# A change to a kernel

A Trainium2 kernel in Tile. Each change is traced through the code before it is run; then its result is given, and at the end why.

## The inputs

From the reference program:

~~~python
D_MODEL = 1024
BATCH = 1
SEQ = 1024
DEPTH = 1
GRID_W = 64
CTX_LEN = 256
ATT_HEADS = 16
ATT_KV_HEADS = 4
ATT_HEAD_DIM = 64
ATT_GROUP = ATT_HEADS // ATT_KV_HEADS
WINDOW = 128
ATT_BLOCK = 128
ROPE_BASE = 10000.0
ATT_SCALE = ATT_HEAD_DIM ** -0.5
ML_HEADS = 4
ML_QK_DIM = 128
ML_V_DIM = 256
ML_CHUNK = 128
D_FF = 2816
CONV_W = 3
EPS = 1e-6
NEG_INF = -1e30
ATT_Q_W = ATT_HEADS * ATT_HEAD_DIM
ATT_KV_W = ATT_KV_HEADS * ATT_HEAD_DIM
ML_QK_W = ML_HEADS * ML_QK_DIM
ML_V_W = ML_HEADS * ML_V_DIM
ML_GATE_W = 2 * 2 * ML_HEADS
IN_SPLITS = (ATT_Q_W, ATT_KV_W, ATT_KV_W, ML_QK_W, ML_QK_W, ML_V_W, ML_V_W, ML_GATE_W, D_MODEL, D_MODEL)
IN_W = ATT_Q_W + 2 * ATT_KV_W + 2 * ML_QK_W + 2 * ML_V_W + ML_GATE_W + 2 * D_MODEL
kernel_name = "hybrid_mlstm_swa_dit_layer"
_drawn_inputs = setup_inputs
def setup_inputs(seed: int = 0) -> dict:
    key = jax.random.key(seed)
    ks = jax.random.split(key, 24)
    f32 = jnp.float32
    def nrm(k, shape, scale):
        return jax.random.normal(k, shape, f32) * scale
    gate_offset = jnp.array([0.0, 3.0], f32).reshape(1, 1, 2, 1)
    return {
        "x": nrm(ks[0], (BATCH, SEQ, D_MODEL), 1.0),
        "c": nrm(ks[1], (BATCH, D_MODEL), 1.0),
        "ctx": nrm(ks[2], (BATCH, CTX_LEN, D_MODEL), 1.0),
        "c_ctx": nrm(ks[3], (D_MODEL,), 1.0),
        "w_mod": nrm(ks[4], (DEPTH, D_MODEL, 6 * D_MODEL), 0.5 * D_MODEL ** -0.5),
        "b_mod": nrm(ks[5], (DEPTH, 6 * D_MODEL), 0.02),
        "norm1_w": 1.0 + nrm(ks[6], (DEPTH, D_MODEL), 0.02),
        "w_in": nrm(ks[7], (DEPTH, D_MODEL, IN_W), D_MODEL ** -0.5),
        "q_norm_w": 1.0 + nrm(ks[8], (DEPTH, ATT_HEAD_DIM), 0.02),
        "k_norm_w": 1.0 + nrm(ks[9], (DEPTH, ATT_HEAD_DIM), 0.02),
        "attn_sink": nrm(ks[10], (DEPTH, ATT_HEADS), 0.5),
        "ml_gate_b": gate_offset + nrm(ks[11], (DEPTH, 2, 2, ML_HEADS), 0.3),
        "ml_norm_w": 1.0 + nrm(ks[12], (DEPTH, ML_V_W), 0.02),
        "w_branch_att": nrm(ks[13], (DEPTH, ATT_Q_W, D_MODEL), ATT_Q_W ** -0.5),
        "w_branch_ml": nrm(ks[14], (DEPTH, ML_V_W, D_MODEL), ML_V_W ** -0.5),
        "w_out": nrm(ks[15], (DEPTH, D_MODEL, D_MODEL), D_MODEL ** -0.5),
        "norm2_w": 1.0 + nrm(ks[16], (DEPTH, D_MODEL), 0.02),
        "w_up": nrm(ks[17], (DEPTH, D_MODEL, 2 * D_FF), D_MODEL ** -0.5),
        "conv_w": nrm(ks[18], (DEPTH, CONV_W, 2 * D_FF), CONV_W ** -0.5),
        "conv_b": nrm(ks[19], (DEPTH, 2 * D_FF), 0.02),
        "w_down": nrm(ks[20], (DEPTH, D_FF, D_MODEL), D_FF ** -0.5),
    }
def setup_inputs(seed=0):
    import zlib
    import numpy as np
    out = dict(_drawn_inputs(seed))
    spreads = {}
    factors = {'ctx': 4.151,
     'b_mod': 2.872,
     'norm1_w': 8.0,
     'q_norm_w': 8.0,
     'k_norm_w': 8.0,
     'attn_sink': 8.0,
     'ml_norm_w': 33.067,
     'norm2_w': 8.0,
     'conv_b': 8.0}
    for name, (base, spread) in spreads.items():
        noise = np.random.default_rng([zlib.crc32(name.encode()), seed]).standard_normal(out[name].shape)
        drawn = base * np.exp(spread * noise) if base else spread * noise
        out[name] = jnp.asarray(drawn.astype(out[name].dtype))
    for name, factor in factors.items():
        out[name] = (out[name] * factor).astype(out[name].dtype)
    return out
~~~

## The kernel

This version passes the check below. Parts that the changes do not touch are left out, as marked.

~~~python
import math
from contextlib import ExitStack
import concourse.bass as bass
import concourse.tile as tile
from concourse import mybir
from concourse._compat import with_exitstack
F32 = mybir.dt.float32
F32R = mybir.dt.float32r
AF = mybir.ActivationFunctionType
ALU = mybir.AluOpType
AX = mybir.AxisListType
PSUM = bass.MemoryType.PSUM
DRAM = bass.MemoryType.DRAM
P = 128
D = 1024
L = 1024
NCTX = 256
NT = NCTX + L
KT = D // P
NB = L // P
NCB = NCTX // P
NBLK = NT // P
HD = 64
NKV = 4
GRP = 4
MLH = 4
DQK = 128
DV = 256
DVA = 258
DFF = 2816
NFC = DFF // P
EPS = 1e-6
NEG = -1e30
class Ctx:
    pass
def copy_act(nc, out, in_, scale=1.0):
    return nc.scalar.activation(out, in_, AF.Copy, scale=scale)
def split_from(nc, hi, lo, src, eng="v"):
    h = copy_act(nc, hi, src)
    (nc.vector if eng == "v" else nc.gpsimd).tensor_tensor(lo, src, hi.bitcast(F32), op=ALU.subtract)
    return h
class Weights:
    def __init__(self, nc, tc, ctx, width, bufs, raw_bufs, name):
        self.nc = nc
        self.W = width
        self.name = name
        self.n = 0
        self.rp = ctx.enter_context(tc.tile_pool(name=f"{name}_raw", bufs=raw_bufs, reuse_waits="tile"))
        self.hp = ctx.enter_context(tc.tile_pool(name=f"{name}_h", bufs=bufs, reuse_waits="tile"))
        self.lp = ctx.enter_context(tc.tile_pool(name=f"{name}_l", bufs=bufs, reuse_waits="tile"))
    def pair(self, src, n, block=None):
# ... lines 52 to 54 left out
        if block is None:
            raw = self.rp.tile([P, 2, self.W], F32, tag="raw", name=f"{self.name}r{i}")[:, :, :n]
# ... lines 57 to 59 left out
        h = self.hp.tile([P, 2, self.W], F32R, tag="h", name=f"{self.name}h{i}")[:, :, :n]
        lo = self.lp.tile([P, 2, self.W], F32R, tag="l", name=f"{self.name}l{i}")[:, :, :n]
        split_from(nc, h, lo, raw)
        return h, lo
    def load(self, src, n, block=None):
        out = []
        for k2 in range(KT // 2):
            h, lo = self.pair(src[:, 2 * k2 : 2 * k2 + 2, :], n, block)
            for j in range(2):
                out.append((h[:, j], lo[:, j]))
        return out
def mm3(nc, ps, lhs, rhs, ls, rs, start=True, stop=True):
    n = len(lhs)
    for i in range(n):
        lh, ll = lhs[i]
        rh, rl = rhs[i]
        nc.tensor.matmul(ps, lh[:, ls], rh[:, rs], start=start and i == 0, stop=False)
        nc.tensor.matmul(ps, lh[:, ls], rl[:, rs], start=False, stop=False)
        nc.tensor.matmul(ps, ll[:, ls], rh[:, rs], start=False, stop=stop and i == n - 1)
def sl(a, n):
    return slice(a, a + n)
@with_exitstack
def layer_kernel(ctx: ExitStack, tc: tile.TileContext, A: dict, out: bass.AP, dbg=None):
    nc = tc.nc
    dbg = dbg or {}
    cp = ctx.enter_context(tc.tile_pool(name="cp", bufs=1, reuse_waits="tile"))
    dr = ctx.enter_context(tc.tile_pool(name="dr", bufs=1, space=DRAM, reuse_waits="tile"))
    ident = cp.tile([P, P], F32, name="ident")
    nc.sync.dma_start(ident, A["ident"])
    expo = cp.tile([P, 16], F32, name="expo")
    nc.gpsimd.memset(expo, -0.5)
    attT_d = dr.tile([D, L], F32, name="attT_d")
    mlT_d = dr.tile([D, L], F32, name="mlT_d")
    sga_d = dr.tile([D, L], F32, name="sga_d")
    sgm_d = dr.tile([D, L], F32, name="sgm_d")
    vecT = cp.tile([P, 256], F32, name="vecT")
    V_C, V_N1, V_N2, V_BM, V_CB, V_CW = 0, 16, 24, 32, 80, 124
    mods = cp.tile([P, 4, KT], F32, name="mods")
    m2 = cp.tile([P, 3, KT], F32, name="m2")
    g_d = [dr.tile([1, D], F32, name=f"g{i}_d") for i in range(2)]
    sil = cp.tile([P, KT, 2], F32, name="sil")
    psx = ExitStack()
    ps1 = psx.enter_context(tc.tile_pool(name="ps_mm", bufs=2, space=PSUM, reuse_waits="tile"))
    pst = psx.enter_context(tc.tile_pool(name="ps_tp", bufs=3, space=PSUM, reuse_waits="tile"))
    psx_s = ExitStack()
    pss = psx_s.enter_context(tc.tile_pool(name="ps_s", bufs=1, space=PSUM, reuse_waits="tile"))
    ph1 = ExitStack()
    hp = ph1.enter_context(tc.tile_pool(name="hTp", bufs=1, reuse_waits="tile"))
    hH = [hp.tile([P, L], F32R, name=f"hH{k}") for k in range(KT)]
    hL = [hp.tile([P, L], F32R, name=f"hL{k}") for k in range(KT)]
    hT = list(zip(hH, hL))
    gtile = hp.tile([P, NBLK, 16], F32, name="gtile")
    gb = hp.tile([P, 16], F32, name="gb")
    def mm_tile(name):
        return ps1.tile([P, 512], F32, tag="mm", name=name)
    def fl_tile(name):
        return ps1.tile([P, 512], F32, tag="fl", name=name, bufs=1)
    def tp_tile(name):
        return pst.tile([P, 512], F32, tag="tp", name=name)
    def s_tile(name):
        return pss.tile([P, 1024], F32, tag="s", name=name)
    kx_d = dr.tile([NCB, P, MLH * DQK], F32, name="kx_d")
    vx_d = dr.tile([NCB, P, MLH * DV], F32, name="vx_d")
    E = Ctx()
# ... lines 124 to 158 left out
def dump(nc, tc, src, dst):
    with tc.tile_pool(name="dump", bufs=2, reuse_waits="tile") as dp:
        for i in range(src.shape[0] // P):
            t = dp.tile([P, src.shape[1]], F32, tag="d", name=f"dump{i}")
            nc.sync.dma_start(t, src[i * P : (i + 1) * P])
            nc.sync.dma_start(dst[i * P : (i + 1) * P], t)
def mod_product(E, pool, n):
    nc, (i, k) = E.nc, divmod(n, KT)
    q, o = i // 2, i % 2 * 4
    if k == 0:
        E.macc = pool.tile([P, 512], F32, tag="macc", name=f"macc{i}", bufs=1)
        E.maccs[i] = E.macc
    w = pool.tile([P, 512], F32, tag="wmod", name=f"wmb{n}", bufs=1)
# ... lines 172 to 178 left out
def mod_row(E, pool, i, bank=None, row=None):
# ... lines 180 to 187 left out
    if i in (1, 7):
        pg = E.tp_tile(f"gT{q}") if bank is None else bank[:, P:]
        nc.tensor.transpose(pg[:KT, :P], E.m2[:, 0], E.ident)
        row = (pool.tile([P, 512], F32, tag="wmod", name=f"grow{q}", bufs=1) if row is None else row)[:KT, :P]
        nc.vector.tensor_copy(row, pg[:KT, :P])
        nc.sync.dma_start(E.g_d[q // 3].rearrange("o (k c) -> (o k) c", c=P), row)
def attention_setup(E, st):
    nc, tc, A = E.nc, E.tc, E.A
    ap = st.enter_context(tc.tile_pool(name="at1", bufs=1, reuse_waits="tile"))
    at = Ctx()
    maskA = ap.tile([P, 640], F32, name="maskA")
    mask7 = ap.tile([P, 512], F32, name="mask7")
    nsink = ap.tile([P, 16], F32, name="nsink")
    sink = ap.tile([P, 16], F32, name="sink")
    qw = ap.tile([P, 2, HD], F32, name="qw")
    TA = [ap.tile([P, NB, HD], F32, name=f"TA{i}") for i in range(2)]
    TB = [ap.tile([P, NB, HD], F32, name=f"TB{i}") for i in range(2)]
    def constants():
        nc.sync.dma_start(qw[:, 0], A["q_norm_w"].to_broadcast([P, HD]))
        nc.sync.dma_start(qw[:, 1], A["k_norm_w"].to_broadcast([P, HD]))
# ... lines 208 to 222 left out
    KcA = ap.tile([P, NKV, NCTX], F32R, name="KcA")
    KcB = ap.tile([P, NKV, NCTX], F32R, name="KcB")
    Vc = ap.tile([P, NCB, NKV, P], F32R, name="Vc")
    at.__dict__.update(maskA=maskA, mask7=mask7, nsink=nsink, sink=sink, qw=qw, TA=TA, TB=TB, KcA=KcA, KcB=KcB, Vc=Vc, constants=constants, tables=tables)
    return at
def stage_startup(E, at):
    nc, tc, A, ident, expo, vecT, mods = E.nc, E.tc, E.A, E.ident, E.expo, E.vecT, E.mods
    mm_tile, tp_tile, s_tile, wts = E.mm_tile, E.tp_tile, E.s_tile, E.wts
    H = KT // 2
    with ExitStack() as st:
        sp = st.enter_context(tc.tile_pool(name="st1", bufs=1, reuse_waits="tile"))
        wp = st.enter_context(tc.tile_pool(name="stw", bufs=2, reuse_waits="tile"))
        xp = st.enter_context(tc.tile_pool(name="stx", bufs=11, reuse_waits="tile"))
        def block(name):
            return xp.tile([P, D], F32, tag="x", name=name)
        rows = sp.tile([P, 2, P], F32, name="vrows")
# ... lines 239 to 247 left out
        ss = sp.tile([P, NBLK], F32, name="ss")
        rs = sp.tile([P, NBLK], F32, name="rs")
        def load(i):
            t = block(f"x{i}")
            src = A["ctx"][i * P : (i + 1) * P] if i < NCB else A["x"][(i - NCB) * P : (i - NCB + 1) * P]
            nc.sync.dma_start(t, src)
            return t
        def norm(i, t):
            junk = wp.tile([P, D], F32, tag="junk", name=f"xj{i}", bufs=1)
            nc.scalar.activation(junk, t, AF.Square, accum_out=ss[:, i : i + 1])
            nc.gpsimd.tensor_scalar(ss[:, i : i + 1], ss[:, i : i + 1], 1.0 / D, EPS, op0=ALU.mult, op1=ALU.add)
            nc.gpsimd.tensor_tensor(rs[:, i : i + 1], ss[:, i : i + 1], expo[:, 0:1], op=ALU.pow)
            nc.vector.tensor_scalar(t, t, rs[:, i : i + 1], None, op0=ALU.mult)
# ... lines 261 to 263 left out
        def modulation(i):
            mrow = sp.tile([P, 1024], F32, name=f"mrow{i}", tag="mrow")[:2]
# ... lines 266 to 276 left out
        def modulated(c, k, hi, lo, src, nm):
            w = hi.shape[1]
            f = sp.tile([P, 512], F32, tag="hf", name=f"hf{nm}", bufs=3)[:, :w]
            nc.scalar.activation(f, src, AF.Identity, bias=mods[:, 2 + c, k : k + 1], scale=mods[:, c, k : k + 1])
            split_from(nc, hi, lo, f)
        hc = [[sp.tile([P, NCTX], F32R, name=f"hc{x}{k}") for x in "HL"] for k in range(KT)]
        xc = []
        def turn_context(k2):
            pt = tp_tile(f"xct{k2}")
            for j in range(2):
                for c in range(NCB):
                    k = 2 * k2 + j
                    nc.tensor.transpose(
                        pt[:, (2 * j + c) * P : (2 * j + c + 1) * P], xc[c][:, k * P : (k + 1) * P], ident
                    )
            return pt
        def context(k2, pt):
            for j in range(2):
                k = 2 * k2 + j
                modulated(1, k, *hc[k], pt[:, j * NCTX : (j + 1) * NCTX], f"c{k}")
        for i in range(2):
            for k in range(KT):
                w = block(f"wm{i}_{k}")
                nc.sync.dma_start(w, A["w_modA"][i][:, k])
                for n in range(2):
                    nc.tensor.matmul(
                        pm[i][n], sil[:, k], w[:, n * 512 : (n + 1) * 512], start=k == 0, stop=k == KT - 1
                    )
                if i == 0 and k in (3, 4):
                    xc.append(load(k - 3))
            if i == 0:
# ... lines 308 to 318 left out
        def k_stack(kf, nh, name):
            w = nh * HD
            kk = wp.tile([P, 512], F32, tag="kk", name=f"kk{name}", bufs=1)
            kh = kk[:, : 2 * w].rearrange("p (h r d) -> p h r d", r=2, d=HD)
            kv = kf.rearrange("p (h d) -> p h d", d=HD)
            for r in range(2):
                copy_act(nc, kh[:, :, r].bitcast(F32R), kv)
            kl = wp.tile([P, 512], F32, tag="kl", name=f"kl{name}", bufs=1)
            kl4 = kl[:, : 2 * w].rearrange("p (h r d) -> p h r d", r=2, d=HD)
            for r in range(2):
                nc.vector.tensor_tensor(kl4[:, :, r].bitcast(F32R), kv, kh[:, :, r], op=ALU.subtract)
            return kk, kl
        def both(ps, w, n, ks):
            for k in ks:
                for c in range(NCB):
                    mm3(nc, ps[c][:, :n], hc[k : k + 2], w[k : k + 2], sl(c * P, P), sl(0, n), k == 0, k == KT - 2)
        X = {}
        def latent(t, k):
            pt = tp_tile(f"xt{t}_{k}")
            for c in range(4):
                nc.tensor.transpose(pt[:, c * P : (c + 1) * P], X[4 * t + c][:, k * P : (k + 1) * P], ident)
            hi, lo = E.hT[k]
            ts = sl(t * 512, 512)
            modulated(0, k, hi[:, ts], lo[:, ts], pt, f"{t}_{k}")
        pieces = [(t, k) for t in range(2) for k in range(KT)]
        def latents(n):
            for _ in range(min(n, len(pieces))):
                t, k = pieces.pop(0)
                if k == 0:
                    for c in range(4):
                        norm(NCB + 4 * t + c, X[4 * t + c])
                latent(t, k)
# ... lines 351 to 362 left out
        def context_keys():
            for c in range(NCB):
                ps = pkc[c]
                sq = wp.tile([P, 256], F32, tag="sq", name=f"sqc{c}", bufs=1)
                nc.scalar.activation(sq, ps[:, :256], AF.Square)
                rstd = wp.tile([P, 4], F32, tag="ssc", name=f"ssc{c}", bufs=2)
# ... lines 369 to 371 left out
                kf = wp.tile([P, 256], F32, tag="qf", name=f"kcf{c}", bufs=2)
# ... lines 373 to 383 left out
        cs = sp.tile([P, NB, HD], F32, name="cs")
        for i in range(4):
# ... lines 386 to 391 left out
            for k in range(0, KT, 2):
# ... lines 393 to 395 left out
                latents(1)
                if i == 1 and k < 4:
                    for c in range(2 * k, 2 * k + 4, 2):
                        X[4 + c // 2] = load(NCB + 4 + c // 2)
# ... lines 400 to 403 left out
            for c in range(NCB):
                ps = pcx[c]
                kvx = wp.tile([P, 388], F32, tag="kvx", name=f"kvx{i}_{c}", bufs=3)
# ... lines 407 to 416 left out
def stage_attention(E, st, at):
# ... lines 418 to 421 left out
    kp = st.enter_context(tc.tile_pool(name="atk", bufs=2, reuse_waits="tile"))
    wp = st.enter_context(tc.tile_pool(name="atw", bufs=2, reuse_waits="tile"))
    pp = st.enter_context(tc.tile_pool(name="atp", bufs=4, reuse_waits="tile"))
    fp = st.enter_context(tc.tile_pool(name="atf", bufs=2, reuse_waits="tile"))
    dp = st.enter_context(tc.tile_pool(name="atm", bufs=1, reuse_waits="tile"))
    G = {}
    S1, S2, S3, S4 = {}, {}, {}, {}
    def proj(g, b):
        if b == 0:
            G[g] = dict(
                w=wts.load(A["w_att0"] if g == 0 else A["w_att"][g - 1], 400 if g == 0 else 384),
                KA=kp.tile([P, L], F32R, tag="KA", name=f"KA{g}"),
                KB=kp.tile([P, L], F32R, tag="KB", name=f"KB{g}"),
                V=kp.tile([P, NB, P], F32R, tag="V", name=f"V{g}"),
# ... lines 436 to 442 left out
        V = G[g]["V"]
        copy_act(nc, V[:, b, 0:HD], ps[:, 320:384])
        nc.vector.tensor_tensor(V[:, b, HD:P], ps[:, 320:384], V[:, b, 0:HD].bitcast(F32), op=ALU.subtract)
        sq = wp.tile([P, 320], F32, tag="sq", name=f"sq{n}", bufs=1)
        nc.scalar.activation(sq, ps[:, :320], AF.Square)
        ss = wp.tile([P, 8], F32, tag="ss", name=f"ss{n}", bufs=6)
# ... lines 449 to 452 left out
        qf = wp.tile([P, 320], F32, tag="qf", name=f"qf{n}", bufs=2)
        t2 = wp.tile([P, 320], F32, tag="t2", name=f"t2{n}", bufs=2)
# ... lines 455 to 459 left out
            def tb(T, a, z):
                return T[:, b, None, a:z].to_broadcast([P, nh, z - a])
# ... lines 462 to 466 left out
    def stacks(g, b):
        n = f"{g}_{b}"
        qf, ss = S1.pop((g, b))
        kf = wp.tile([P, 2, HD], F32, tag="kf", name=f"kf{n}", bufs=2)
# ... lines 471 to 475 left out
        QT = wp.tile([P, 512], F32R, tag="QT", name=f"QT{n}", bufs=3)
# ... lines 477 to 487 left out
    def scores(g, b):
# ... lines 489 to 492 left out
        W = nl + NCTX
        off = 512 - nl
        mask = maskA[:, 128:640] if b == 0 else (mask7 if b == NB - 1 else maskA)
        KA, KB = G[g]["KA"], G[g]["KB"]
        st4 = wp.tile([P, 16], F32, tag="st", name=f"st{n}", bufs=4)
        Ps = []
        for h in range(4):
# ... lines 500 to 505 left out
            pm = pp.tile([P, 640], F32, tag="P", name=f"P{n}_{h}", bufs=8)
# ... lines 507 to 522 left out
    def pv(g, b):
# ... lines 524 to 528 left out
        def values(kb):
            ph, plo = parts[kb]
            v = G[g]["V"][:, b0 + kb] if kb < b1 - b0 else Vc[:, kb - (b1 - b0), g]
            nc.tensor.matmul(po, v, ph, start=kb == 0, stop=False)
            nc.tensor.matmul(po, v, plo, start=False, stop=kb == nk - 1)
        for kb in range(nk):
# ... lines 535 to 537 left out
            ph = pp.tile([P, 512], F32R, tag="ph", name=f"ph{n}_{kb}", bufs=3)
            plo = pp.tile([P, 512], F32R, tag="pl", name=f"pl{n}_{kb}", bufs=3)
# ... lines 540 to 545 left out
        o2 = wp.tile([HD, 512], F32, tag="o2", name=f"o2{n}", bufs=1)
# ... lines 547 to 552 left out
    FW = {}
    def filler(n):
        c, t = n // 2, n % 2
        if t == 0:
            fh = fp.tile([P, KT, P], F32R, tag="fh", name=f"fh{c}")
            fl = fp.tile([P, KT, P], F32R, tag="fl", name=f"fl{c}")
            for i in range(2):
                raw = wts.rp.tile([P, 2, 400], F32, tag="raw", name=f"fr{c}_{i}").rearrange("p a b -> p (a b)")
# ... lines 561 to 566 left out
        o = fp.tile([P, 512], F32, tag="fo", name=f"fo{c}_{t}", bufs=1)
# ... lines 568 to 570 left out
    SKIPS = (6, 12, 18)
    seq = [(g, b) for g in range(NKV) for b in range(NB)]
    N = len(seq)
    for n in range(N + 5):
# ... lines 575 to 580 left out
        if 0 <= n - 4 < N:
            pv(*seq[n - 4])
        if n not in SKIPS and n < N + len(SKIPS):
            filler(n - sum(s < n for s in SKIPS))
        if n < N:
            for i in range(3 * n // 2, 3 * (n + 1) // 2):
                mod_product(E, dp, i)
def stage_mlstm(E, st):
    nc, tc, A, ident, expo, hT, wts, dr = E.nc, E.tc, E.A, E.ident, E.expo, E.hT, E.wts, E.dr
    mm_tile, tp_tile, s_tile, mlT_d, gtile = E.mm_tile, E.tp_tile, E.s_tile, E.mlT_d, E.gtile
    E.psx_s.close()
    psd = E.psx_s.enter_context(tc.tile_pool(name="ps_d", bufs=2, space=PSUM, reuse_waits="tile"))
    E.d_tile = lambda name: psd.tile([P, 512], F32, tag="d", name=name)
    mp = st.enter_context(tc.tile_pool(name="ml1", bufs=1, reuse_waits="tile"))
    kp = st.enter_context(tc.tile_pool(name="mlk", bufs=13, reuse_waits="tile"))
    vp = st.enter_context(tc.tile_pool(name="mlv", bufs=13, reuse_waits="tile"))
    mlw = mp.tile([P, 2 * MLH], F32, name="mlw")
    nc.sync.dma_start(mlw, A["ml_norm_w"])
    mlmask = mp.tile([P, 2, P], F32, name="mlmask")
    nc.sync.dma_start(mlmask, A["mlmask"])
    ones2 = mp.tile([P, 4], F32, name="ones2")
    nc.gpsimd.memset(ones2, 0.0)
    nc.gpsimd.memset(ones2[:, 0:1], 1.0)
    zz = mp.tile([P, P], F32, name="zz")
    nc.gpsimd.memset(zz, 0.0)
    ones = mp.tile([P, P], F32, name="onesm")
    nc.gpsimd.memset(ones, 1.0)
    def b512(name):
        return bp.tile([P, 512], F32R, tag="b512", name=name)
    H = {}
    def orders(h):
        f = list(range(NBLK))
        bk = [1, 0] + list(range(NBLK - 1, NCB - 1, -1))
        return [(0, f), (1, bk)] if h % 2 == 0 else [(1, bk), (0, f)]
    def v_tiles(h, j, src):
        vh = vp.tile([P, DVA], F32R, tag="VH", name=f"VH{h}_{j}")
        vl = vp.tile([P, DVA], F32R, tag="VL", name=f"VL{h}_{j}")
        nc.gpsimd.tensor_copy(vh[:, DV:DVA], ones2[:, 0:2])
        nc.gpsimd.tensor_copy(vl[:, DV:DVA], ones2[:, 2:4])
        split_from(nc, vh[:, 0:DV], vl[:, 0:DV], src)
        return vh, vl
    def proj_kv(h):
        w = wts.load(A["w_ml"][h], 384)
        ks, vs = [None] * NBLK, [None] * NBLK
        for j in orders(h)[0][1]:
            k = kp.tile([P, DQK], F32, tag="k", name=f"k{h}_{j}")
            if j < NCB:
                nc.sync.dma_start(k, E.kx_d[j][:, h * DQK : (h + 1) * DQK])
                vr = kp.tile([P, DV], F32, tag="vr", name=f"vr{h}_{j}", bufs=2)
                nc.sync.dma_start(vr, E.vx_d[j][:, h * DV : (h + 1) * DV])
                vs[j] = v_tiles(h, j, vr)
            else:
                ps = mm_tile(f"kv{h}_{j}")
                mm3(nc, ps[:, :384], hT, w, sl((j - NCB) * P, P), sl(0, 384))
                copy_act(nc, k, ps[:, 0:DQK], scale=DQK ** -0.5)
                vs[j] = v_tiles(h, j, ps[:, 128:384])
            ks[j] = k
            if h == 0 and j - NCB in (0, 3, 6):
                branch_sums()
        H.setdefault(h, {}).update(k=ks, V=vs)
    def proj_q(h):
        w = wts.load(A["w_mlqo"][h], 384)
        H.setdefault(h, {})["wqo"] = w
        qT = []
        for t in range(2):
            ps = mm_tile(f"q{h}_{t}")
            mm3(nc, ps, w, hT, sl(0, DQK), sl(t * 512, 512))
            qh, ql = b512(f"qh{h}_{t}"), b512(f"ql{h}_{t}")
            split_from(nc, qh, ql, ps)
            qT.append((qh, ql))
        H[h]["qT"] = qT
    def trans_k(h):
        kT = []
        for t in range(2):
            pt = tp_tile(f"kT{h}_{t}")
            for c in range(4):
                nc.tensor.transpose(pt[:, c * P : (c + 1) * P], H[h]["k"][NCB + 4 * t + c], ident)
            kh, kl = b512(f"kh{h}_{t}"), b512(f"kl{h}_{t}")
            split_from(nc, kh, kl, pt)
            kT.append((kh, kl))
        H[h]["kT"] = kT
    def proj_o(h):
        w = H[h]["wqo"]
        sgs = [rp.tile([P, 4, DV], F32, tag="sg", name=f"sg{h}_{t}", bufs=2) for t in range(2)]
        for cc in range(NB) if h % 2 else range(NB - 1, -1, -1):
            ps = mm_tile(f"mo{h}_{cc}")
            mm3(nc, ps[:, :DV], hT, w, sl(cc * P, P), sl(DQK, DV))
            fn = AF.Sigmoid if h == MLH - 1 else AF.Copy
            nc.scalar.activation(sgs[cc // 4][:, cc % 4], ps[:, :DV], fn)
        H[h]["sg"] = sgs
    GC = {}
    def gate_math():
        with ExitStack() as s2:
            gp = s2.enter_context(tc.tile_pool(name="gt", bufs=1, reuse_waits="tile"))
            def t128(name):
                return gp.tile([P, P], F32, name=name)
            lf = gp.tile([P, NBLK, 8], F32, name="lf")
            gv = gtile.rearrange("p j (d f h) -> p j d f h", d=2, f=2)
            fin = gp.tile([P, NBLK, 8], F32, name="fin")
            nc.vector.tensor_copy(fin.rearrange("p j (d h) -> p j d h", d=2), gv[:, :, :, 1])
            e = gp.tile([P, NBLK, 8], F32, name="ge")
            nc.scalar.activation(e, fin, AF.Abs)
            nc.scalar.activation(e, e, AF.Exp, scale=-1.0)
            u1 = gp.tile([P, NBLK, 8], F32, name="gu")
            nc.vector.tensor_scalar(u1, e, 1.0, None, op0=ALU.add)
            nc.scalar.activation(lf, u1, AF.Ln)
            r1 = gp.tile([P, NBLK, 8], F32, name="gr")
            nc.vector.tensor_scalar(r1, u1, -1.0, None, op0=ALU.add)
# ... lines 689 to 696 left out
            def place(dst, src_of):
                d4 = dst.rearrange("p (d x) -> p d x", d=2)
                f3 = d4[:, 0, 0:40].rearrange("p (h j) -> p h j", h=4)
                b3 = d4[:, 1, 0:40].rearrange("p (h j) -> p h j", h=4)
                nc.vector.tensor_copy(f3, src_of(0, 0, NBLK))
                nc.vector.tensor_copy(b3[:, :, 1::-1], src_of(1, 0, NCB))
                nc.vector.tensor_copy(b3[:, :, NBLK - 1 : NCB - 1 : -1], src_of(1, NCB, NBLK))
# ... lines 704 to 706 left out
            def to_rows(src, name):
                pt = tp_tile(f"gT{name}")
                nc.tensor.transpose(pt[:, :P], src, ident)
                o = t128(name)
                nc.vector.tensor_copy(o[0:64], pt[0:64, :P])
                nc.vector.tensor_copy(o[64:128], pt[64:128, P - 1 :: -1] if False else pt[64:128, 0:P][:, ::-1])
                return o
# ... lines 714 to 722 left out
            row = gp.tile([1, 3 * P], F32, name="grow_s")
            nc.vector.tensor_copy(row[:, 0 : 2 * P], pr[0:1, 0 : 2 * P])
            mrow = gp.tile([1, P], F32, name="gmrow")
            nc.vector.memset(mrow, 0.0)
            sc = gp.tile([1, 16], F32, name="gsc")
# ... lines 728 to 737 left out
            mprev = gp.tile([P, 1], F32, name="gmp")
# ... lines 739 to 753 left out
            dec = mp.tile([P, P], F32, name="dec")
            nc.vector.tensor_copy(dec, pd[:, :P])
            def nat(src, name):
                o = t128(name)
                nc.vector.tensor_copy(o[0:64], src[0:64])
                nc.vector.tensor_copy(o[64:128], src[64:128, ::-1])
                return o
            un = nat(u, "gun")
            u_d = dr.tile([P, P], F32, name="u_d")
# ... lines 763 to 768 left out
            call = mp.tile([P, 512], F32, name="gcall")
            nc.vector.tensor_copy(call, pcs)
            GC.update(u_d=u_d, dec=dec, col=lambda nm, r: call[:, cols[nm] + r : cols[nm] + r + 1])
    def rowidx(d, h, c):
        if d == 0:
            j = c
        else:
            j = (NCB - 1 - c) if c < NCB else NCB + (NBLK - 1 - c)
        return d * 64 + h * NBLK + j
    DM = {}
    def decays(h):
        for i in range(2):
            for d, _ in orders(h):
                t = i ^ d
                u = DM[h, t, d] = wp.tile([P, 4, P], F32, tag="ub", name=f"ub{h}_{t}_{d}", bufs=4)
# ... lines 784 to 792 left out
    EARLY = 2
    def states(h):
        col, ks, VA = GC["col"], H[h]["k"], H[h]["V"]
        Cs = [None, None]
        CHL = [{}, {}]
        def update(d, i, c):
            r = rowidx(d, h, c)
            nm = f"{h}_{d}_{i}"
            kh = wp.tile([P, DQK], F32R, tag="kwh", name=f"kwh{nm}", bufs=3)
            kl = wp.tile([P, DQK], F32R, tag="kwl", name=f"kwl{nm}", bufs=3)
            wk = col("wK", r)
            E.kw = nc.gpsimd.tensor_scalar(kh, ks[c], wk, 1.0, op0=ALU.mult, op1=ALU.mult)
            nc.vector.scalar_tensor_tensor(kl, ks[c], wk, kh.bitcast(F32), op0=ALU.mult, op1=ALU.subtract)
            pd = psd.tile([P, 512], F32, tag="d", name=f"dC{nm}")
            mm3(nc, pd[:, :DVA], [(kh, kl)], [VA[c]], sl(0, P), sl(0, DVA))
            if i == 0:
                Cs[d] = wp.tile([P, DVA], F32, tag=f"C{d}", name=f"C{nm}", bufs=1)
                nc.vector.tensor_copy(Cs[d], pd[:, :DVA])
            else:
                nc.vector.scalar_tensor_tensor(
                    Cs[d], Cs[d], GC["dec"][:, r : r + 1], pd[:, :DVA], op0=ALU.mult, op1=ALU.add
                )
            if i >= NCB - 1:
                ch = wp.tile([P, DVA], F32R, tag=f"CH{d}", name=f"CH{nm}", bufs=3)
                cl = wp.tile([P, DVA], F32R, tag=f"CL{d}", name=f"CL{nm}", bufs=3)
                split_from(nc, ch, cl, Cs[d])
                CHL[d][i + 1] = (ch, cl)
# ... lines 820 to 823 left out
    def core(h):
# ... lines 825 to 828 left out
        SD = [[None, None], [None, None]]
# ... lines 830 to 840 left out
        hf = rp.tile([P, NB, DV], F32, tag="hf", name=f"hf{h}", bufs=1)
        def output(d, i, c, first):
# ... lines 843 to 850 left out
            num = wp.tile([P, 260], F32, tag="num", name=f"nm{nm}", bufs=3)
# ... lines 852 to 873 left out
    def halves(h):
        return (1, 0) if h % 2 == 0 else (0, 1)
    def readout(h):
        hf, sgs = H[h]["hf"], H[h]["sg"]
        for t in halves(h):
            if h < MLH - 1:
                nc.scalar.activation(sgs[t], sgs[t], AF.Sigmoid)
            rr = rp.tile([P, 8], F32, tag="rr", name=f"rr{h}_{t}", bufs=2)
            for c in range(4):
                junk = rp.tile([P, 512], F32, tag="mo", name=f"rj{h}_{t}_{c}", bufs=2)
# ... lines 884 to 889 left out
    def turn(h):
        hf = H[h]["hf"]
        for t in halves(h):
            for v in range(2):
                pt = tp_tile(f"mt{h}_{t}_{v}")
                for c in range(4):
                    nc.tensor.transpose(pt[:, c * P : (c + 1) * P], hf[:, 4 * t + c, v * P : (v + 1) * P], ident)
                o = rp.tile([P, 512], F32, tag="mo", name=f"mo{h}_{t}_{v}", bufs=2)
                nc.scalar.activation(o, pt, AF.Copy, scale=mlw[:, 2 * h + v : 2 * h + v + 1])
                nc.sync.dma_start(mlT_d[h * DV + v * P : h * DV + (v + 1) * P, t * 512 : (t + 1) * 512], o)
    E.sums_d = {n: dr.tile([P, 4, KT // 2, 512], F32, name=f"{n}_d") for n in ("s_ba", "t_at", "s_bm")}
    SUMS = [(n, i) for n in ("s_ba", "t_at", "s_bm") for i in range(KT // 2)]
    def branch_sums():
        n, i = SUMS.pop(0)
        two = [rp.tile([P, 4, DV], F32, tag="sg", name=f"{n}{i}_{j}", bufs=2) for j in range(2)]
        x, y, z, w = [t.rearrange("p c d -> p (c d)")[:, o : o + 512] for t in two for o in (0, 512)]
        tt = nc.vector.tensor_tensor
        if n[0] == "s":
            wb = A["w" + n[1:]]
            for o, src in ((x, wb[0, :, i]), (y, wb[1, :, i]), (z, wb[1, :, i + 4]), (w, wb[0, :, i + 4])):
                nc.scalar.dma_start(o, src)
            tt(z, y, z, op=ALU.add)
            tt(y, x, y, op=ALU.subtract)
            tt(x, z, x, op=ALU.subtract)
            tt(w, w, x, op=ALU.subtract)
            res = z, x, y, w
        else:
            for o, r, t in ((x, i, 0), (y, i, 1), (w, i + 4, 0), (z, i + 4, 1)):
                nc.scalar.dma_start(o, E.attT_d[r * P : (r + 1) * P, t * 512 : (t + 1) * 512])
            tt(x, y, x, op=ALU.subtract)
            tt(y, z, y, op=ALU.subtract)
            tt(z, z, x, op=ALU.subtract)
            tt(w, w, z, op=ALU.subtract)
            res = x, z, y, w
        for j, o in enumerate(res):
            nc.sync.dma_start(E.sums_d[n][:, j, i], o)
    gate_math()
    bp = st.enter_context(tc.tile_pool(name="mlb", bufs=15, reuse_waits="tile"))
    wp = st.enter_context(tc.tile_pool(name="mlw", bufs=2, reuse_waits="tile"))
    rp = st.enter_context(tc.tile_pool(name="mlr", bufs=2, reuse_waits="tile"))
    proj_kv(0)
    trans_k(0)
    states(0)
    proj_q(0)
    decays(0)
    for h in range(MLH):
        core(h)
        if h + 1 < MLH:
            decays(h + 1)
        proj_o(h)
        readout(h)
        if h + 1 < MLH:
            proj_kv(h + 1)
            states(h + 1)
        turn(h)
        if h + 1 < MLH:
            proj_q(h + 1)
            trans_k(h + 1)
            for _ in range((3, 3, 3)[h]):
                branch_sums()
def stage_tail(E, st):
    nc, tc, A, ident, expo, vecT, dr, out, dbg = E.nc, E.tc, E.A, E.ident, E.expo, E.vecT, E.dr, E.out, E.dbg
    attT_d, mlT_d, sga_d, sgm_d = E.attT_d, E.mlT_d, E.sga_d, E.sgm_d
    mm_tile, tp_tile, s_tile = E.mm_tile, E.tp_tile, E.s_tile
    V_N2, V_BM, V_CB, V_CW = 24, 32, 80, 124
    tp1 = st.enter_context(tc.tile_pool(name="tl1", bufs=1, reuse_waits="tile"))
    sX, sA = ExitStack(), ExitStack()
    left = lambda name, bufs: sX.enter_context(tc.tile_pool(name=name, bufs=bufs, reuse_waits="tile"))
    xts = [left(f"xt{i}", 8) for i in range(6)]
    rawp, op4p, op2p = left("ffr", 2), left("ffo", 10), left("ffq", 4)
    xts.append(left("xt6", 8))
    nx = [0]
    def op4(name, dt=F32R):
        return op4p.tile([P, 1024], dt, tag="o4", name=name)
    def op2(name, dt=F32R):
        return op2p.tile([P, 512], dt, tag="o2", name=name)
    def load_raw(src, nm, ks=range(2)):
        raws = {}
        for k4 in ks:
            raws[k4] = raw = rawp.tile([P, 4, 512], F32, tag="raw", name=f"{nm}r{k4}")
            for k2 in range(2):
                E.lastw = nc.sync.dma_start(raw[:, 2 * k2 : 2 * k2 + 2], src[:, 4 * k4 + 2 * k2 : 4 * k4 + 2 * k2 + 2, :])
        return raws
    def load_w(src, nm, gate=None, ks=range(2), raws=None):
        out = []
        for k4 in ks:
            raw = (raws or load_raw(src, nm, [k4]))[k4]
            for k2 in range(2):
                if gate is not None:
                    two = raw[:, 2 * k2 : 2 * k2 + 2]
                    nc.vector.tensor_tensor(two, two, gate[:, None, :].to_broadcast([P, 2, 512]), op=ALU.mult)
                h, lo = op4(f"{nm}h{k4}_{k2}"), op4(f"{nm}l{k4}_{k2}")
                E.wh = split_from(nc, h, lo, raw[:, 2 * k2 : 2 * k2 + 2].rearrange("p k c -> p (k c)"))
                for j in range(2):
                    out.append((h[:, j * 512 : (j + 1) * 512], lo[:, j * 512 : (j + 1) * 512]))
        return out
    xm_d = dr.tile([L, D], F32, name="xm_d")
    y1_d = dr.tile([D, L], F32, name="y1_d")
    sM = ExitStack()
    mp = sM.enter_context(tc.tile_pool(name="tlm", bufs=1, reuse_waits="tile"))
    gp = sM.enter_context(tc.tile_pool(name="tlg", bufs=1, reuse_waits="tile"))
    def x512(name, dt=F32R, pool=None):
        if pool is None:
            pool = nx[0] % 56 // 8
            nx[0] += 1
        return xts[pool].tile([P, 512], dt, tag="x", name=name)
    g1b = tp1.tile([P, D], F32, name="g1b")
    g2b = tp1.tile([P, D], F32, name="g2b")
    m2 = E.m2[:, 1:3]
    tiles = [(n, t, c) for n in range(2) for t in range(2) for c in range(4)]
    def place(n, t, c):
        r0 = n * 512 + c * P
        return slice(r0, r0 + P), slice(t * 512, (t + 1) * 512)
    def ahead(pool, src, tag, nm, bufs, order):
        got, todo = {}, list(order)
        def take(*which):
            while todo and (which not in got or len(got) < bufs - 4):
                j = todo.pop(0)
                got[j] = pool.tile([P, 512], F32, tag=tag, name=f"{nm}{j[0]}{j[1]}{j[2]}", bufs=bufs)
                rs, ts = place(*j)
                nc.scalar.dma_start(got[j], src[rs, ts])
            return got.pop(which, None)
        return take
    t0, t1 = slice(0, 512), slice(512, 1024)
    tt = nc.vector.tensor_tensor
    def factors(src, wb, T, S):
        rows = lambda k, t: lambda k0: src[(k + k0) * P : (k + k0 + 2) * P, t].rearrange("(k p) t -> p k t", p=P)
        cols8 = lambda n, k: lambda k0: wb[n][:, k + k0 : k + k0 + 2]
        sums = lambda s, i: lambda k0: s[:, i, k0 : k0 + 2]
        return [
            (rows(0, t0), cols8(0, 0)), (rows(4, t0), cols8(0, 4)), (sums(T, 1), sums(S, 1)), (sums(T, 0), sums(S, 0)),
            (sums(T, 2), sums(S, 2)), (rows(4, t1), sums(S, 3)), (sums(T, 3), cols8(1, 4)),
        ]
    sd = E.sums_d
    FACT = {
# ... lines 1025 to 1027 left out
    HOME = {"a": (6, 0, 2, 5) * 3 + (6, 0), "m": (3, 5, 2) * 4 + (5, None)}
    ML, SPLIT = {}, {}
    def ml_sums(i):
        if i == 0:
            for m in (0, 1):
                ML[m] = rawp.tile([P, 4, 512], F32, tag="raw", name=f"tm{m}")
# ... lines 1034 to 1043 left out
    def operand(nm, i, x):
        p, k0 = i // 2, i % 2 * 2
        if nm == "m" and x == "a" and p in (2, 3, 4, 6):
            raw = ML[{2: 1, 3: 0, 4: 2, 6: 3}[p]][k0 : k0 + 2]
        else:
            if nm == "a" and x == "w" and i < 2:
                raw = rawp.tile([P, 2, 512], F32, tag="raw", name=f"b{nm}{x}r{i}")
# ... lines 1051 to 1060 left out
    def operands(nm, i):
        return list(zip(operand(nm, i, "a"), operand(nm, i, "w")))
# ... lines 1063 to 1070 left out
    def branch(nm, sg_d, pool):
        nonlocal y1
        u2, m1 = [[x512(f"b{nm}{u}{c}", F32, pool) for c in range(4)] for u in "um"]
        got, before = {}, y1
        def fetch(j):
            for q in quarters[4 * j : 4 * j + 4]:
                rs, ts = place(*q)
                got[q] = [gp.tile([P, 512], F32, tag="sg", name=f"sg{nm}{q[0]}{q[1]}{q[2]}", bufs=8), None]
                nc.scalar.dma_start(got[q][0], sg_d[rs, ts])
                if nm == "m" and j == 0:
                    fetch1(q)
        def fetch1(q):
            rs, ts = place(*q)
            got[q][1] = mp.tile([P, 512], F32, tag="y1", name=f"y1{q[0]}{q[1]}{q[2]}", bufs=4)
            nc.scalar.dma_start(got[q][1], y1_d[rs, ts])
        def gated(q, c, src, dst=None):
# ... lines 1087 to 1101 left out
            with ExitStack() as pin:
                if 0 and (nm, i) in SPLIT:
                    pin.enter_context(tc.issue_after(SPLIT[nm, i].ins))
                split_from(nc, yh, yl, sg)
            yT[q[1]][q[0] * 4 + c] = (yh, yl)
        X, Y = sets if nm == "a" else sets[::-1]
        for p in range(7):
            ps = (X, Y)[p % 2]
            for i in (2 * p, 2 * p + 1):
                if queue:
                    ready.append(operands(*queue.pop(0)))
                if i in FETCH[nm]:
                    fetch(FETCH[nm].index(i))
                if nm == "m" and i == 7:
                    for c in range(4):
                        fetch1((1, 1, c))
                if nm == "a" and i in SUMS_AT:
                    ml_sums(SUMS_AT.index(i))
                for j, (a, w) in enumerate(ready.pop(0)):
                    k = i % 2 * 2 + j
                    for c in range(4):
                        cs = sl(c * P, P)
                        product(nc, ps[c], [(w[0][:, cs], w[1][:, cs])], [a], p in (0, 1, 3) and k == 0, k == 3)
            for c in range(4):
                if p == 0:
# ... lines 1127 to 1143 left out
    SUMS_AT = (4, 6, 8, 10)
    FETCH = dict(a=(0, 4, 6, 12), m=(0, 4, 9, 12))
# ... lines 1146 to 1149 left out
    def norm_factors():
        nc.vector.scalar_tensor_tensor(m2[:, 1], m2[:, 1], 1.0, vecT[:, V_N2 : V_N2 + KT], op0=ALU.add, op1=ALU.mult)
        nc.vector.tensor_scalar(m2[:, 1], m2[:, 1], float(D) ** 0.5, None, op0=ALU.mult)
    sM.close()
    accp = sA.enter_context(tc.tile_pool(name="accp", bufs=8, side="right", reuse_waits="tile"))
    acc = [None] * NB
    for b in (4, 5, 6, 7, 0, 1, 2, 3):
        acc[b] = accp.tile([P, D], F32, tag="a", name=f"acc{b}")
        nc.sync.dma_start(acc[b], A["x"][b * P : (b + 1) * P])
    xj = tp1.tile([P, 640], F32, name="xj")[:, :512]
    def project(n, b, w):
        ps = mm_tile(f"op{n}_{b}")
        mm3(nc, ps, yT[b // 4], w, sl((b % 4) * P, P), sl(0, 512))
        half = acc[b][:, n * 512 : (n + 1) * 512]
        if n == 0:
            o = op2(f"og{b}", F32)
            E.og = nc.vector.tensor_tensor(o, ps, g1b[:, 0:512], op=ALU.mult)
            nc.vector.tensor_tensor(half, o, half, op=ALU.add)
        else:
            nc.vector.tensor_tensor(half, ps, half, op=ALU.add)
            nc.sync.dma_start(xm_d[b * P : (b + 1) * P], acc[b])
    RS = {}
    def square(b, n=1):
        if n == 0:
            RS[b] = tp1.tile([P, 4], F32, name=f"rrx{b}")
        rr = RS[b]
        sq = nc.scalar.activation(xj, acc[b][:, n * 512 : (n + 1) * 512], AF.Square, accum_out=rr[:, n : n + 1])
        if n == 0:
            return sq
        nc.gpsimd.tensor_scalar(rr[:, 2:3], rr[:, 0:1], rr[:, 1:2], D * EPS, op0=ALU.add, op1=ALU.add)
        nc.gpsimd.tensor_tensor(rr[:, 3:4], rr[:, 2:3], expo[:, 0:1], op=ALU.pow)
    def scale(b, dst=None):
        nc.vector.tensor_scalar(acc[b] if dst is None else dst, acc[b], RS[b][:, 3:4], None, op0=ALU.mult)
    H = KT // 2
    B = {}
    homes = dict(b11=5, b21=6, t2=4, t1=0, b22=1, t3=2, t4=3)
    def put(m, k, src, s=slice(0, 512)):
        if B.setdefault(m, [None] * H)[k] is None:
            B[m][k] = [x512(f"{m}{x}{k}", pool=homes[m]) for x in "hl"]
        split_from(nc, *[o[:, s] for o in B[m][k]], src)
    def affine(f, pt, k):
        nc.scalar.activation(f, pt, AF.Identity, bias=m2[:, 0, k : k + 1], scale=m2[:, 1, k : k + 1])
    def raw0(k):
        return acc[k // 2][:, (k % 2) * 512 : (k % 2 + 1) * 512]
    def first_half(k0):
        for k in range(k0, k0 + H):
            pt = tp_tile(f"x2t{k}")
            for c in range(4):
                nc.tensor.transpose(pt[:, c * P : (c + 1) * P], xs[c][k // 4][:, (k % 4) * P : (k % 4 + 1) * P], ident)
            affine(raw0(k), pt, k)
            put("b11" if k < H else "b21", k % H, raw0(k))
# ... lines 1201 to 1218 left out
    def t3(g, k):
        f = RAW[g][k]
        sub(f[:, cols[0]], f[:, cols[1]], f[:, cols[0]])
    def put_t1(g):
        for k in range(H):
            put("t1", k, raw0(k)[:, cols[g]], cols[g])
    NK = NFC // 2
    T = dr.tile([P, 4, NK, 512], F32, name="wt_d")
    E.w_early = 3
    def weight_sums(k, a0, a1, b0, b1, eng=None):
        for w, i, o in ((a0, 0, k), (a1, 1, k), (b0, 0, NK + k), (b1, 1, NK + k)):
            (eng or nc.sync).dma_start(w, A["w_dn"][i, :, o])
        sub(a0, a1, a0)
        sub(a1, b1, a1)
        sub(b1, b1, a0)
        sub(b0, b0, b1)
        for i, o in enumerate((a0, b1, a1, b0)):
            nc.sync.dma_start(T[:, i, k], o)
    psc = E.psx_s
    U = Units(
        nc, lambda j: A["w_up"][j], lambda n: rawp.tile([P, KT, 256], F32, tag="raw", name=n), op4, op2,
        lambda tag, n: dict(A=mm_tile, F=E.fl_tile, B=tp_tile, C=lambda n: E.c_tile(n))[tag](n),
        lambda tag, n: accp.tile([P, L], F32, tag="a", name=n), B,
# ... lines 1242 to 1257 left out
    psc = st.enter_context(tc.tile_pool(name="ps_c", bufs=2, space=PSUM, reuse_waits="tile"))
    E.c_tile = lambda n: psc.tile([P, 512], F32, tag="C", name=n)
# ... lines 1260 to 1310 left out
def product(nc, ps, lhs, rhs, start, stop=True):
    n = len(lhs)
    for i in range(n):
        (lh, ll), (rh, rl) = lhs[i], rhs[i]
        nc.tensor.matmul(ps, lh, rh, start=start and i == 0, stop=False, skip_group_check=True)
        nc.tensor.matmul(ps, lh, rl, start=False, stop=False, skip_group_check=True)
        nc.tensor.matmul(ps, ll, rh, start=False, stop=stop and i == n - 1, skip_group_check=True)
class Units:
    def __init__(self, nc, src, raw, op4, op2, bank, out, B):
        self.nc, self.src, self.raw, self.op4, self.op2, self.bank, self.out, self.B = nc, src, raw, op4, op2, bank, out, B
        self.raws, self.R1, self.mid, self.S, self.Q = {}, {}, {}, {}, {}
    @staticmethod
    def v(t):
        return t.rearrange("p (k c) -> p k c", c=P)
    @staticmethod
    def op(pair, o):
        return pair[o : o + 4]
    def pair(self, j, nm, new, src):
        p = self.v(new(f"{nm}h{j}")), self.v(new(f"{nm}l{j}"))
        split_from(self.nc, *p, src)
        return [(p[0][:, k], p[1][:, k]) for k in range(p[0].shape[1])]
    def lead(self, j):
        self.raws[j] = raw = self.raw(f"ur{j}")
        self.nc.sync.dma_start(raw, self.src(j))
        if j != 2:
            self.R1[j] = self.pair(j, "r1", self.op4, raw[:, :, 0:P])
    def lead_first(self, j):
        raw = self.v(self.op4(f"uf{j}", F32))
        self.nc.sync.dma_start(raw, self.src(j)[:, :, 0:P])
        self.R1[j] = self.pair(j, "r1", self.op4, raw)
    def first_mm(self, j):
        nc, B, r1 = self.nc, self.B, self.R1.pop(j)
        pa, pc = self.bank("F" if j == 2 else "A", f"pa{j}"), self.bank("C", f"pc{j}")
        product(nc, pa, self.op(r1, 0), B["b11"], True)
        product(nc, pc, self.op(r1, 4), B["b21"], True)
        self.mid[j] = pa, pc
    def first_ev(self, j):
        nc = self.nc
        pa, pc = self.mid[j]
        ua = self.out("u", f"ua{j}")
        copy_act(nc, ua[:, 0:512], pa)
        nc.vector.tensor_tensor(ua[:, 0:512], pc, ua[:, 0:512], op=ALU.add)
        self.mid[j] = pa, ua
    def first(self, j):
        self.first_mm(j)
        self.first_ev(j)
    def prep(self, j):
        raw, t = self.raws[j], self.nc.vector.tensor_tensor
        a11, a21, a22 = raw[:, 0:4, 0:P], raw[:, 0:4, P:256], raw[:, 4:8, P:256]
        s12 = self.v(self.op4(f"s12_{j}", F32))
        t(s12[:, 0:4], a21, a22, op=ALU.add)
        t(s12[:, 4:8], s12[:, 0:4], a11, op=ALU.subtract)
        self.S[j] = s12
        self.Q[j] = [self.pair(j, "q1", self.op4, s12)]
    def prep2(self, j):
        raw, t = self.raws.pop(j), self.nc.vector.tensor_tensor
        a11, a12, a21, a22 = raw[:, 0:4, 0:P], raw[:, 4:8, 0:P], raw[:, 0:4, P:256], raw[:, 4:8, P:256]
        s34 = self.v(self.op4(f"s34_{j}", F32))
        t(s34[:, 0:4], a11, a21, op=ALU.subtract)
        t(s34[:, 4:8], a12, self.S.pop(j)[:, 4:8], op=ALU.subtract)
        self.Q[j] += [self.pair(j, "q2", self.op4, s34), self.pair(j, "r2", self.op2, a22)]
    def prep_apart(self, j, new):
        raw, t = self.raws[j], self.nc.vector.tensor_tensor
        a11, a12, a21, a22 = raw[:, 0:4, 0:P], raw[:, 4:8, 0:P], raw[:, 0:4, P:256], raw[:, 4:8, P:256]
        s1, s2, s3, s4 = [self.v(new(f"s{i}_{j}", F32)) for i in range(1, 5)]
        t(s1, a21, a22, op=ALU.add)
        t(s2, s1, a11, op=ALU.subtract)
        t(s4, a12, s2, op=ALU.subtract)
        t(s3, a11, a21, op=ALU.subtract)
        self.Q[j] = [sum([self.pair(j, f"q1{i}", new, s) for i, s in enumerate((s1, s2))], [])]
        self.S[j] = s3, s4
    def prep2_apart(self, j):
        h, lo = [self.v(self.op4(f"q2{x}{j}")) for x in "hl"]
        for i, s in enumerate(self.S.pop(j)):
            split_from(self.nc, h[:, 4 * i : 4 * i + 4], lo[:, 4 * i : 4 * i + 4], s)
        r2 = self.pair(j, "r2", self.op2, self.raws.pop(j)[:, 4:8, P:256])
        self.Q[j] += [[(h[:, k], lo[:, k]) for k in range(8)], r2]
# ... lines 1388 to 1409 left out
def stage_ffn(E, st):
    nc, tc, A, vecT, dr, out = E.nc, E.tc, E.A, E.vecT, E.dr, E.out
    xm_d, g2b, U, ur = E.xm_d, E.g2b, E.U, E.accp
    V_CB, V_CW = 80, 124
    sA, sX = E.sA, E.sX
    NK, H = NFC // 2, slice(0, 512)
    f_d = dr.tile([DFF, L], F32, name="f_d")
    s1_d, s2_d = [dr.tile([NK * P, L], F32, name=f"{n}_d") for n in ("fs1", "fs2")]
    T, weight_sums = E.T, E.weight_sums
    rawp, op4, op2 = E.rawp, E.op4, E.op2
    def conv_gate(j, ua, ug):
        res = []
        for u, ch in ((ua, j), (ug, NFC + j)):
            r = ur.tile([P, L], F32, tag="a", name=f"cv{j}_{ch}")
            def cw(i):
                return vecT[:, V_CW + 44 * i + ch : V_CW + 44 * i + ch + 1]
# ... lines 1426 to 1436 left out
    def hidden_sums(k, fb):
        fa, o = [ur.tile([P, L], F32, tag="a", name=f"f{x}{k}") for x in "as"]
        nc.sync.dma_start(fa, f_d[k * P : (k + 1) * P])
        tt(o[:, t0], fa[:, t0], fa[:, t1], op=ALU.subtract)
        tt(fa[:, t1], fa[:, t1], fb[:, t1], op=ALU.add)
        tt(fa[:, t0], fa[:, t1], fa[:, t0], op=ALU.subtract)
        tt(o[:, t1], fb[:, t0], fa[:, t0], op=ALU.subtract)
        nc.sync.dma_start(s1_d[k * P : (k + 1) * P], fa)
        nc.sync.dma_start(s2_d[k * P : (k + 1) * P], o)
    def rows(src, k0, cs):
        return lambda k, n: src[(k0 + k) * P : (k0 + k + n) * P, cs].rearrange("(k p) t -> p k t", p=P)
    def wrows(n, k0):
        return lambda k, m: A["w_dn"][n][:, k0 + k : k0 + k + m]
    def trows(i):
        return lambda k, m: T[:, i, k : k + m]
    PRODS = [
# ... lines 1453 to 1462 left out
    def operands(i):
        p, k0, n = pieces[i]
        if i % 7 < 2:
            raw = rawp.tile([P, 2, D], F32, tag="raw", name=f"dr{i}")
# ... lines 1467 to 1481 left out
    def sums(j, a):
        if 0 <= j < NK:
            if j >= E.w_early:
                weight_sums(j, *[w[:, t] for w in [ur.tile([P, L], F32, tag="a", name=f"w{x}{j}") for x in "ab"] for t in (t0, t1)])
        elif j >= NK:
            hidden_sums(j - NK, a)
# ... lines 1488 to 1508 left out
    dx = st.enter_context(tc.tile_pool(name="ffx", bufs=4, side="right", reuse_waits="tile"))
    U2 = [E.x512(f"u2_{c}", F32, 3) for c in range(4)]
    U4 = [E.x512(f"u4_{c}", F32, 3) for c in range(4)]
    def finish(q, ps, add):
# ... lines 1513 to 1515 left out
        for c in range(4):
            x = dx.tile([P, 512], F32, tag="xm", name=f"xm{q}{c}")
# ... lines 1518 to 1528 left out
    def ahead(q, add):
        r, ns = q[0], (t0, t1)[q[1]]
        xm = []
        for c in range(4):
            x = dx.tile([P, 512], F32, tag="xm", name=f"xa{c}")
            nc.sync.dma_start(x, xm_d[(4 * r + c) * P : (4 * r + c + 1) * P, ns])
            tt(add[c], add[c], g2b[:, ns], op=ALU.mult)
            tt(x, x, add[c], op=ALU.add)
            xm.append(x)
        return xm
    LAST = list(range(48, 64))
    def last_row():
        n = LAST.pop(0)
        i, k = divmod(n, KT)
        macc, w = U4[i % 2], U4[2 + n % 2]
        nc.sync.dma_start(w, A["w_modB"][i][:, k])
        if k == 0:
            E.maccs[i] = macc
            nc.vector.tensor_scalar(macc, w, E.sil[:, 0:1], None, op0=ALU.mult)
        else:
            nc.vector.scalar_tensor_tensor(macc, w, E.sil[:, k : k + 1], macc, op0=ALU.mult, op1=ALU.add)
    TAIL = 3
# ... lines 1551 to 1554 left out
    for p in range(7):
# ... lines 1556 to 1558 left out
        if p == 6:
            XM = ahead((1, 0), U2)
        while ix < len(pieces) and pieces[ix][0] == p:
            ops += ready[ix] if ix < len(ready) else operands(ix)
            ix += 1
# ... lines 1564 to 1570 left out
            for k in range(n0, min(len(ops), NK - TAIL if p == 6 else NK)):
                (fh, fl), w = ops[k]
                for c in range(4):
                    cs = sl(c * P, P)
                    product(nc, ps[c], [(fh[:, cs], fl[:, cs])], [w], first and k == 0, k == NK - 1)
        if p == 0:
            for c in range(4):
# ... lines 1578 to 1603 left out
    def pk(w):
        return np.ascontiguousarray(w.reshape(-1, P, w.shape[1]).transpose(1, 0, 2))
# ... lines 1606 to 1632 left out
    def halves(w):
        return np.stack([pk(w[:, :512]), pk(w[:, 512:])])
# ... lines 1635 to 1658 left out
def kernel(**inputs):
# ... lines 1660 to 1664 left out
    A = {
        k: nc.dram_tensor(f"in_{k}", v.shape, mybir.dt.from_np(v.dtype), kind="ExternalInput").ap()
        for k, v in arrays.items()
    }
    out = nc.dram_tensor("out_0", (L, D), F32, kind="ExternalOutput").ap()
# ... lines 1670 to 1674 left out
~~~

## The check

Each version is built for the chip and then run in the instruction-level simulator with its race detector on. The run must end, and the outputs must be finite and agree with the reference within bounds. A version can fail by a data race, a semaphore race, a deadlock, NaN or inf, wrong values, a read of memory that it has not written, or a refusal by the build. The simulator fills memory that was never written with NaN and refuses most reads of bytes that still belong to an earlier tile. Tile gives a tile its slot at its first write; tiles of one tag take their slots in the order in which the code first writes them, while other ready work may be reordered; a deadlock over slots is found when the kernel is built. The race detector takes semaphore waits and drains, with what follows from them, as order. Queue order serves between TensorE's matmuls and transposes, except in the row-tile case below; on another engine it does not order a compute instruction's write after an earlier compute instruction's read, whatever the distance. It also counts as data races, when nothing orders them, two engines on one PSUM bank and 32-partition quadrant, reads included; two matmuls from different row tiles of one tiling mode into one bank and quadrant; and two Pool instructions in which different Q7 cores both read or both write the same 16 partitions, the cores being counted from each operand's start partition. A wait on an engine's compute instruction covers its earlier compute instructions. Most reads of SBUF or PSUM bytes last written under another tensor's name are refused, padding included.

## Change 1, to the kernel above

~~~diff
--- before.py
+++ after.py
@@ -635,7 +635,7 @@
                 copy_act(nc, k, ps[:, 0:DQK], scale=DQK ** -0.5)
                 vs[j] = v_tiles(h, j, ps[:, 128:384])
             ks[j] = k
-            if h == 0 and j - NCB in (0, 3, 6):
+            if h == 0 and j - NCB in (0, 3):
                 branch_sums()
         H.setdefault(h, {}).update(k=ks, V=vs)
     def proj_q(h):
@@ -945,7 +945,7 @@
         if h + 1 < MLH:
             proj_q(h + 1)
             trans_k(h + 1)
-            for _ in range((3, 3, 3)[h]):
+            for _ in range((4, 3, 3)[h]):
                 branch_sums()
 def stage_tail(E, st):
     nc, tc, A, ident, expo, vecT, dr, out, dbg = E.nc, E.tc, E.A, E.ident, E.expo, E.vecT, E.dr, E.out, E.dbg
~~~

### Trace

1. The diff, hunk by hunk.
- Hunk 1, `proj_kv`: for h = 0, `branch_sums()` is called at `j - NCB in (0, 3)` instead of `(0, 3, 6)`. One call is removed. It touches `SUMS`, tag "sg" of pool `rp` (bufs=2, [P, 4, 256] fp32), `A["w_ba"]` and `E.sums_d`.
- Hunk 2, head loop: the calls after `trans_k(h + 1)` become (4, 3, 3) instead of (3, 3, 3). One call is added at h = 0, on the same buffers.

2. Call count. `SUMS` has 3 names × `KT // 2` = 12 entries. Before: 3 + 3 + 3 + 3 = 12. For h = 0, `orders(0)[0][1]` is j = 0..9, so j − 2 runs −2..7 and meets 0 and 3 once each, giving 2 calls. The head loop calls for h = 0, 1, 2 only (`h + 1 < MLH`), giving 4 + 3 + 3 = 10. The total is 12. Does `SUMS.pop(0)` hit an empty list, or leave an entry behind? Neither, since 12 pops drain 12 entries.

3. Order of entries.
- Before: `proj_kv(0)` takes s_ba0..2; h = 0 takes s_ba3, t_at0, t_at1; h = 1 takes t_at2, t_at3, s_bm0; h = 2 takes s_bm1..3.
- After: `proj_kv(0)` takes s_ba0 (j = 2) and s_ba1 (j = 5); h = 0 takes s_ba2, s_ba3, t_at0, t_at1; h = 1 and h = 2 are unchanged.
Only s_ba2 moves. `n, i` come from the pop, so it still writes `E.sums_d["s_ba"][:, j, 2]` for j = 0..3.

4. Inputs of the moved call. With `n[0] == "s"`, `wb = A["w_ba"]`, read at `wb[0, :, 2]`, `wb[1, :, 2]`, `wb[1, :, 6]` and `wb[0, :, 6]`. These are entries of `A`, declared as `ExternalInput`, so they do not depend on position. The four DMAs fill x, y, z, w, which are both 512-column halves of both tiles, before any `tt` reads them. No byte is read unwritten.

5. Readers of `sums_d`. `stage_tail` takes `sd = E.sums_d` and reads through `sums(S, i)`, that is `s[:, i, k0 : k0 + 2]`. The moved write is still inside `stage_mlstm`, which sets `E.sums_d` and so is traced before the tail. `sums_d` entries are tiles of pool `dr`, so Tile records the write-then-read dependency. The Trainium skill, page "DMA: Bandwidth & Descriptors", warns that a shared queue does not order two DMAs and only the completion semaphore does. Here that wait comes from Tile's tracking of the tile, not from the sync queue. The `FACT` lines are left out.

6. Slots of tag "sg", two slots. The sequence in code order after the change is: s_ba0 pair, s_ba1 pair, `sg0_*` pair from `proj_o(0)`, s_ba2, s_ba3, t_at0 and t_at1 pairs, then the `sg1_*` pair. Can s_ba2 wait for a slot whose release depends on it? The holders are `sg0_0` and `sg0_1`. They are written in `proj_o(0)` and used in `readout(0)` (`hf, sgs = H[h]["hf"], H[h]["sg"]`). `turn(0)` reads only `hf`, and `H[h]["sg"]` appears in no later printed line. All of this precedes the loop of `branch_sums()`. Lines 884 to 889 of `readout` and most of `core` are left out. Nothing printed in `readout(0)` reads `sums_d`, so no cycle forms.

7. Inside a pair. The first DMA (x) takes one slot and the third (z) takes the other. The s_ba3 pair then needs both released. The last accessors are the four `nc.sync.dma_start(E.sums_d[n][:, j, i], o)` stores, which depend only on s_ba2's own `tt` chain. Each pair frees itself without needing a third slot, so four pairs in a row chain as three did. `sg1_*` is first written in `proj_o(1)`, after t_at1's stores.

8. Engine neighbours at the new place. ScalarE: the loads follow `split_from` in `trans_k(1)` and precede s_ba3's loads. VectorE: four `tt` follow the subtract of `trans_k(1)`, all in SBUF from partition 0, so the two-input quadrant hang condition in "VectorE: DVE Perf Modes" is not met. In-place steps such as `tt(y, x, y)` then `tt(x, z, x)` are a write after a read on one engine, which Tile tracks per tile. No PSUM bank is touched.

9. The removed place, j = 8 of `proj_kv(0)`. What waits leave with it? Of the data waits, only those on the two "sg" tiles and `sums_d`. The k, VH, VL and mm tiles carry their own dependencies. `sg0_*` now takes its slots from s_ba1 instead of s_ba2, after s_ba1's stores. Pools, shapes and bufs are unaltered, so space is the same.

10. Weighing. The count stays 12, the pop order is unchanged, and the same values reach the same `sums_d` slices. The riskiest new access is s_ba2's load into the slot last held by `sg0_*`. It is closed by `readout(h)` standing before `for _ in range((4, 3, 3)[h])` and by the wait for the released slot of tag "sg" in `rp`. A small risk remains that the scheduler meets a slot cycle through lines left out. The forecast is a pass.

Verdict before the run: it passes the check (chance of passing: 94 in 100).

### Result

The version passed the check.

## Why change 1 passed

A near version produced NaN or inf:

~~~text
NonfiniteError: s_bm_d_7428 has 65536 nan elements, 50%
~~~

From that version to this one:

~~~diff
--- before.py
+++ after.py
@@ -946,5 +946,5 @@
             proj_q(h + 1)
             trans_k(h + 1)
-            for _ in range((3, 3, 3)[h]):
+            for _ in range((4, 3, 3)[h]):
                 branch_sums()
 def stage_tail(E, st):
~~~

The change moves one `branch_sums()` call, and it holds because the number of calls still equals the length of `SUMS`. This rule comes from the code: `SUMS` has 3 × `KT // 2` = 12 entries, each call pops one, and each entry writes `E.sums_d[n][:, j, i]` for j = 0..3.

The shortened condition `j - NCB in (0, 3)` in `proj_kv` gives 2 calls, so the head loop must give 10. `range((4, 3, 3)[h])` gives exactly that, since it runs for h = 0, 1, 2. The pop order is unchanged. Only ("s_ba", 2) moves, and its loads come from `A["w_ba"]`.

The near version keeps `(3, 3, 3)`, so it makes 2 + 9 = 11 calls. The last entry, ("s_bm", 3), is never popped, and index 3 of `s_bm_d` is never written. The tail reads `s[:, i, k0 : k0 + 2]`, and `k0 = i % 2 * 2` gives 2, covering indices 2 and 3. That is 128 × 2 × 512 = 131072 elements, of which 128 × 512 = 65536 are unwritten. This matches "65536 nan elements, 50%". The message names the tensor but not the reading instruction, so that read is the likely one. On a chip it would return stale DRAM bytes (not run).

The trace in hindsight. Step 2 decided it: 2 + 4 + 3 + 3 = 12 pops for 12 entries, and the near version's NaN in `s_bm_d` shows what a missing pop costs. Step 3's pop order recounts correctly. Step 5 rested on the left-out `FACT` lines for which slices the tail reads. Step 6 rested on left-out lines of `core` and `readout` for the last use of the "sg" tiles. The result settles step 10's open doubt: the build found no slot cycle on tag "sg" with four pairs in a row.

To carry over. When calls that pop from a fixed work list are moved between loops, count them over every trip against the list's length. One call too few raises nothing at build time and leaves the last entry's DRAM slice unwritten for its later reader.
